# A change to a kernel

A Trainium2 kernel in raw Bass. Each change is traced through the code before it is run; then its result is given, and at the end why.

## The inputs

From the reference program:

~~~python
D_MODEL = 1024
BATCH = 1
SEQ = 512
DEPTH = 1
POOL_WINDOWS = (2, 4, 8, 16)
POOL_GROUPS = 4
POOL_GROUP_DIM = 128
POOL_WIDTH = POOL_GROUPS * POOL_GROUP_DIM
ATTN_HEADS = 8
ATTN_HEAD_DIM = 128
ATTN_WIDTH = ATTN_HEADS * ATTN_HEAD_DIM
KV_DIM = ATTN_HEAD_DIM
IDX_HEADS = 4
IDX_DIM = 64
TOPK_MAX = 256
Q_BLOCK = 128
N_BUCKETS = 32
MAX_DISTANCE = 128
N_MEM = 256
MEM_HEADS = 4
MEM_HEAD_DIM = 128
MEM_WIDTH = MEM_HEADS * MEM_HEAD_DIM
D_FF = -(-8 * D_MODEL // (3 * 256)) * 256
EPS = 1e-6
IN_SPLITS = (POOL_WIDTH, ATTN_WIDTH, KV_DIM, KV_DIM, IDX_HEADS * IDX_DIM, IDX_DIM, IDX_HEADS, D_MODEL, D_MODEL)
IN_WIDTH = sum(IN_SPLITS)
DEPTH_2 = 2
HEAD_DIM = 64
ATTN_WIDTH_2 = D_MODEL
N_Q_HEADS = ATTN_WIDTH_2 // HEAD_DIM
N_KV_HEADS = N_Q_HEADS // 4
Q_PER_KV = N_Q_HEADS // N_KV_HEADS
KV_WIDTH = N_KV_HEADS * HEAD_DIM
WINDOW = 128
ATTN_BLOCK = 128
D_INNER = D_MODEL
SSM_HEAD_DIM = 64
N_SSM_HEADS = D_INNER // SSM_HEAD_DIM
N_SSM_GROUPS = 2
D_STATE = 128
def setup_inputs(seed=0):
    out = dict(first_inputs(seed))
    for name, value in second_inputs(seed + 1).items():
        if name != "x":
            out[name + "_2"] = value
    return out
def setup_inputs(seed=0):
    import zlib
    import numpy as np
    out = dict(_drawn_inputs(seed))
    spreads = {}
    factors = {'norm_mix_post': 3.158,
     'pool_scale': 2.955,
     'norm_mem_pre': 3.69,
     'norm_mem_post': 3.562,
     'norm_ffn_pre': 3.335,
     'norm_ffn_post': 4.828,
     'conv_b_2': 7.653,
     'd_skip_2': 3.964,
     'ssm_norm_w_2': 24.552,
     'sinks_2': 4.912}
    for name, (base, spread) in spreads.items():
        noise = np.random.default_rng([zlib.crc32(name.encode()), seed]).standard_normal(out[name].shape)
        drawn = base * np.exp(spread * noise) if base else spread * noise
        out[name] = __import__('jax').numpy.asarray(drawn.astype(out[name].dtype))
    for name, factor in factors.items():
        out[name] = (out[name] * factor).astype(out[name].dtype)
    return out
~~~

## The kernel

This version passes the check below. Parts that the changes do not touch are left out, as marked.

~~~python
from contextlib import ExitStack
import numpy as np
import concourse.bass as bass
from concourse import mybir
F32 = mybir.dt.float32
F32R = mybir.dt.float32r
I32 = mybir.dt.int32
ALU = mybir.AluOpType
ACT = mybir.ActivationFunctionType
AX = mybir.AxisListType.X
P = 128
T = 512
NT = T // P
D = 1024
KD = D // P
BLOCKS = 8
RING = 4
# ... lines 18 to 24 left out
POOL_WINDOWS = (2, 4, 8, 16)
D_FF = 2816
# ... lines 27 to 29 left out
C_ID, C_ONE, C_CAUS, C_TRIL, C_DIST, C_HOT, C_INV, C_SLOPE = 0, 128, 256, 384, 512, 896, 1280, 1344
C_N = 1360
# ... lines 32 to 36 left out
    def __init__(self, sem, step=1):
        self.sem, self.step, self.n, self.at = sem, step, 0, {}
    def add(self, *key):
        self.n += self.step
        assert self.at.setdefault(key, self.n) == self.n, key
        return self.sem, self.step
# ... lines 43 to 46 left out
        return self
    matmul = transpose = activation = tensor_tensor = tensor_scalar = scalar_tensor_tensor = nothing
    tensor_copy = tensor_reduce = tensor_tensor_scan = reciprocal = max = match_replace = memset = nothing
    dma_start = wait_ge = then_inc = nothing
DMA_SIGNALS = ("par", "con", "lpar", "mem", "strip", "stored_rows", *(f"x{k}" for k in range(KD)),
# ... lines 52 to 58 stand in the diff
    "lo", "summed", "scaled", "step", "indexed", "chosen", "masked", "evened", "moved", "gated", "updated",
    "convolved", "decay", "chunked", "merged",
)
class Memory:
    def __init__(self, nc, ctx, ins, out):
        base = (nc.sbuf_base + 63) // 64 * 64
        def at(name, kb, shape, dt=F32):
            size = 4 * int(np.prod(shape[1:]))
            assert base + kb * KB + size <= nc.sbuf_top, (name, kb, size)
            return nc.alloc_sbuf_tensor_at(name, shape, dt, offset=base + int(kb * KB))
        self.ins, self.out = ins, out
        self.bank, self.unit = {}, {}
# ... lines 71 to 79 left out
        self.CON = at("CON", 104, [P, C_N])
# ... lines 81 to 85 left out
        Z = 111.5
        self.IDENT = self.CON[:, C_ID:C_ID + P]
        self.ONEC = self.CON[:, C_ONE:C_ONE + 1]
# ... lines 89 to 94 left out
        self.BH = at("BH", Z + 33, [P, KD, T], F32R)
        self.BL = at("BL", Z + 49, [P, KD, T], F32R)
        self.vF = at("vF", Z + 65, [P, T])
        self.qI = at("qI", Z + 67, [P, 2, T])
        self.kI = at("kI", Z + 71, [P, T])
        self.SC = {q: at(f"SC{q}", Z + a, [P, (q + 1) * P]) for q, a in ((1, 90), (2, 91), (3, 92.5))}
# ... lines 101 to 108 stand in the diff
        self.memX = at("memX", Z + 65, [P, KD, NM])
        self.MH = at("MH", Z + 33, [P, KD, NM], F32R)
        self.ML = at("ML", Z + 41, [P, KD, NM], F32R)
        self.kM = at("kM", Z + 0, [P, 4, NM])
        self.vM = at("vM", Z + 4, [P, 2, T])
# ... lines 114 to 146 left out
        self.ACV = at("ACV", Z + 57.5, [P, 2, T])
        self.TCV = at("TCV", Z + 61.5, [P, 2, T])
        self.vWF = at("vWF", Z + 65.5, [P, 2, T])
        self.DTW = at("DTW", Z + 72, [P, 4, T])
MASK_AT = [256, 0, 384, 768]
# ... lines 152 to 157 stand in the diff
    return t.unsqueeze(2).to_broadcast([P, n, w])
def low_by_gpsimd(m, u):
    return m.unit.get(("mixed", 3), 0) + 2 <= u <= m.unit.get(("a", KD - 1), 0) + 1
def split(m, s, u):
    return s["unit_low" if low_by_gpsimd(m, u) else "unit_split"](u)
def sync_program(e, m, s, n_units):
    for u in range(n_units):
        if u >= RING:
            e.wait_ge(*split(m, s, u - RING))
        e.dma_start(m.RAW[:, u % RING, :], m.ins["ws"][u]).then_inc(*s[f"raw{u % RING}"].add(u))
        if u < RING:
            for k in ((1,), (2, 3), (4, 5), (6, 7))[u]:
                e.dma_start(m.X[:, k, :], m.ins["x"][:, k, :]).then_inc(*s[f"x{k}"].add())
        if u == RING - 1:
            e.dma_start(m.CON[:, :], m.ins["con"]).then_inc(*s["con"].add())
            e.dma_start(m.LPARS[:, :, :], m.ins["lpar"]).then_inc(*s["lpar"].add())
    for k in range(KD):
        e.wait_ge(*s["copied"]("ln", 1, k))
        e.dma_start(m.out[:, k, :], m.X[:, k, :]).then_inc(*s["stored"].add(k))
    e.wait_ge(*s["stored"](KD - 1))
# ... lines 178 to 185 stand in the diff
            *s["unit_low"].add(u))
    e.wait_ge(*s["stored_rows"]())
    e.dma_start(m.STRIP[:, :, :], m.ins["scratch"].rearrange("h p c -> h (p c)")[:, 127:127 + P * 383]
                .rearrange("h (p c) -> p h c", c=383)[:, :, 0:256]).then_inc(*s["strip"].add())
    for L in range(2):
        e.wait_ge(*s["decay"](L))
        e.dma_start(m.ins["decays"][L], m.acF[0:16, :]).then_inc(*s["rates"].add(L))
        e.wait_ge(*s["rates"](L))
        def decays(c, g):
            if c or g:
                e.wait_ge(*s["exped"]("decays", L, c if g else c - 1, 1 - g))
            e.dma_start(m.A[:, :, :], m.ins["decays"][L, 8 * g:8 * g + 8, c * P:(c + 1) * P].partition_broadcast(P)).then_inc(
                *s["rates_spread"].add(L, c, g))
        def weights(c, t):
            e.wait_ge(*s["moved"]("winweight", L, c, t))
            e.dma_start(m.ins["weights"][L, c, t].rearrange("h q p -> (h q) p"), m.WROW[t][:, :]).then_inc(
                *s["weights"].add(L, c, t))
            e.wait_ge(*s["weights"](L, c, t))
            if c:
                e.wait_ge(*s["evened"]("win", L, c - 1, t))
            elif t:
                e.wait_ge(*s["turned"]("dt", L))
            for hh in range(2):
                i = e.dma_start(m.WSP[t][64 * hh:64 * hh + 64, :],
                                m.ins["weights"][L, c, t, hh].rearrange("q p -> (q p)").partition_broadcast(64))
# ... lines 211 to 218 left out
def tensor_program(e, m, s):
# ... lines 220 to 223 left out
    def free(b):
        if b in emptied:
            e.wait_ge(*emptied[b])
    def product(o, hi, lo, nk, key, ks=None, cols=P, more=False, need=None, parts="hl"):
        for k in ks or range(nk):
# ... lines 229 to 234 left out
            if "h" in parts:
                w = e.matmul(o, wh, hi(k), start=k == 0, stop=False, skip_group_check=True)
# ... lines 237 to 249 left out
    def dense(hi, lo, nk, key, reader, n=T, **how):
# ... lines 251 to 254 left out
    def group(hi, lo, nk, keys, reader, stage, between=None, before=None):
        m.bank.update((key, 2 + i) for i, key in enumerate(keys))
        for k in range(nk):
            if before:
                before(k)
            e.wait_ge(*s["hi"](*stage, k))
# ... lines 261 to 268 left out
            e.wait_ge(*s["lo"](*stage, k))
# ... lines 270 to 300 left out
    def shifted_total(L, k):
        e.wait_ge(*s["updated"]("z", L, k))
        first = k == KD - 2
# ... lines 304 to 307 left out
        if first:
            e.wait_ge(*s["summed"](("ln", L), k))
            free(7)
            src = m.SUMS
        else:
            w.then_inc(*s["total"].add("rest", L))
            emptied[6] = s["step"](("ln", L), "rest")
            e.wait_ge(*s["squared"](("ln", L), k))
            src = m.SQ[:, k % 2, :]
# ... lines 317 to 321 left out
    def shifted_spread(L):
        for b, c, made in ((6, 44, "root"), (7, 60, "offset")):
            e.wait_ge(*s["step"](("ln", L), made))
            free(b)
            for q in range(NT):
                w = mm(psum[b][:, q * P:(q + 1) * P], m.ST[:, c + q:c + q + 1].to_broadcast([P, P]), m.IDENT, q == 0, True)
            w.then_inc(*s["spread"].add(("ln", L), b))
            emptied[b] = s["step"]("offset", L, KD - 1)
    e.wait_ge(*s["zeros"]())
    for i in range(WARM):
        mm(psum[7][:, :], m.UP[:, 0, 0:P], m.UP[:, 0, 0:T], True, True)
    def mix_total():
        e.wait_ge(*s["con"]())
# ... lines 335 to 345 left out
    free(5)
# ... lines 347 to 350 left out
    def index_scores(q, heads=range(4)):
        keys = (q + 1) * P
        e.wait_ge(*s["scaled"]("qi", 1))
        e.wait_ge(*s["indexed"]("k"))
        for h in heads:
            half, b = slice(64 * (h % 2), 64 * (h % 2) + 64), 2 + h % 2
            free(b)
            mm(psum[b][:, 0:keys], m.qI[half, h // 2, q * P:(q + 1) * P], m.kI[half, 0:keys], True, True).then_inc(
                *s["scores"].add("index", q, h))
            emptied[b] = s["relu"](q, h)
    index_scores(1)
    for g in range(4):
        if g < 3:
            dense(A_hi, A_lo, KD, ("pool", g + 1), "scaled")
        if g == 0:
            free(4)
            mm(psum[4][0:8, 0:384], m.PAR[0:32, Q_TAB:Q_TAB + 8], m.CON[0:32, C_HOT:C_HOT + 384], True, True).then_inc(
                *s["rows"].add())
            emptied[4] = s["rowed"]()
    def poolgate(j):
        dense(A_hi, A_lo, KD, ("poolgate", j), "gated")
    def pool_part(j):
        dense(lambda k: m.BH[:, 4 + k, :], lambda k: m.BL[:, 4 + k, :], 4, ("a", j), "merged", more=j % 2 == 0,
# ... lines 374 to 393 stand in the diff
        t = h % 2
        e.wait_ge(*s["scaled"]("q", h))
        for q, (b, c, last) in ((0, (2, 0, 0)), (2, (2, 128, 1)), (1, (3, 0, 1)), (3, (4, 0, 1))):
            keys = (q + 1) * P
            if c == 0:
                free(b)
            w = mm(psum[b][:, c:c + keys], m.qC[:, t, q * P:(q + 1) * P], m.kT[:, 0:keys], c == 0, True)
# ... lines 401 to 404 left out
    def turn_probs(h):
        t = h % 2
        e.wait_ge(*s["evened"](h))
        for b, blocks in ((5, (0,)), (6, (1, 3)), (7, (2,))):
            free(b)
# ... lines 410 to 416 left out
    def weigh_values(h):
# ... lines 418 to 421 left out
        free(b)
# ... lines 423 to 426 left out
        emptied[b] = s["lo"]("att", h)
# ... lines 428 to 442 left out
    for j in range(KD):
        dense(lambda k: m.BH[:, k, :], lambda k: m.BL[:, k, :], KD, ("b", j), "updated",
              need=lambda k: e.wait_ge(*s["lo"]("att", k)))
# ... lines 446 to 453 left out
    for j in range(4):
        dense(lambda k: m.MH[:, k, :], lambda k: m.ML[:, k, :], KD, ("km", j), "scaled", n=NM,
              need=lambda k: e.wait_ge(*s["lo"]("memrows", k)))
# ... lines 457 to 463 left out
    def value_unit(v):
        u = place["block"] // BLOCKS
        e.wait_ge(*split(m, s, u))
        for kk in range(2):
            k = 2 * v + kk
            for t in range(2):
# ... lines 470 to 472 left out
                first = mm(o, m.MH[:, k, tk], m.WH[:, u % RING, w], k == 0, False)
                if kk == 0 and t == 0:
                    first.then_inc(*s["unit_read"].add(u - 1))
# ... lines 476 to 544 left out
    for j in range(KD):
        dense(lambda k: m.DH[:, k, :], lambda k: m.DL[:, k, :], KF, ("down", j), "copied",
              need=lambda k: e.wait_ge(*s["lo"]("d", k)))
# ... lines 548 to 551 left out
    for L in range(2):
# ... lines 553 to 582 left out
        def win_logits(c, t):
            e.wait_ge(*s["copied"]("qw", L, c, t))
            for q in (1, 2, 3, 0):
                for hh in range(2):
# ... lines 587 to 592 left out
                    if q in (2, 0):
                        w.then_inc(*s["scores"].add("win", L, c, t, hh, b))
# ... lines 595 to 597 left out
        def win_turn(c, t):
            for hh in range(2):
                pw = [m.PW[hh][:, WIN_AT[q]:WIN_AT[q] + (256 if q else P)] for q in range(NT)]
                e.wait_ge(*s["exped"]("win", L, c, t, hh))
                for kb in range(NT):
# ... lines 603 to 608 left out
                    if kb % 2:
                        w.then_inc(*s["turned"].add("win", L, c, t, hh, b))
# ... lines 611 to 617 left out
        def win_values(c, t):
# ... lines 619 to 628 left out
            w.then_inc(*s["values"].add("win", L, c, t))
# ... lines 630 to 732 left out
        def shift():
            e.wait_ge(*s["summed"]("z", L, KD - 3))
            free(6)
            mm(psum[6][:, :], m.CON[:, C_ONE:C_ONE + P], m.SUMS[:, :], True, True).then_inc(*s["total"].add("shift", L))
            emptied[6] = s["rstd"]("shift", L)
        for j, at, between in ((KD - 2, 4, shift), (KD - 1, 2 * KD - 4, lambda: shifted_total(L, KD - 2))):
# ... lines 739 to 752 left out
def scalar_program(e, m, s, n_units):
    fed = [0]
    def feed(last):
        for u in range(fed[0], min(last + 1, n_units)):
            e.wait_ge(*s[f"raw{u % RING}"](u))
            if u >= RING:
                e.wait_ge(*s["unit_read"](u - RING))
            e.activation(m.WH[:, u % RING, :], m.RAW[:, u % RING, :], ACT.Copy).then_inc(*s["unit_hi"].add(u))
        fed[0] = max(fed[0], last + 1)
    def bank(*key):
        return m.psum[m.bank[key]][:, :]
    def copy(o, src, signal, *key, scale=1.0):
        e.activation(o, src, ACT.Copy, scale=scale).then_inc(*s[signal].add(*key))
    def square(key, k, src, nt=NT):
# ... lines 767 to 770 left out
        e.activation(o, src, ACT.Square).then_inc(*s["squared"].add(key, k))
    def rstd(key, slot, nt=NT):
        e.wait_ge(*s["spread"](key))
        copy(m.RSTD[:, slot, 0:nt * P], m.psum[6][:, 0:nt * P], "rstd", key)
    def tanh(o, src, *key, scale=0.5):
        e.activation(o, src, ACT.Tanh, scale=scale).then_inc(*s["tanhed"].add(*key))
    def feed_group(first, k):
        if k % 2:
            feed(first + 3 + k // 2)
    def x_group(stage, gain, update, first):
        for k in range(KD):
            e.wait_ge(*s["updated"]("x", update, k))
            copy(m.AH[:, k, :], m.X[:, k, :], "hi", stage, k, scale=gain(k))
            square(stage, k, m.X[:, k, :])
            feed_group(first, k)
    def project(stage, Y, j):
        e.wait_ge(*s["tile"](stage, j))
        square(stage, j, bank(stage, j))
        copy(Y[:, j, :], bank(stage, j), "copied", stage, j)
    e.dma_start(m.PAR[:, :], m.ins["par"]).then_inc(*s["par"].add())
    e.dma_start(m.X[:, 0, :], m.ins["x"][:, 0, :]).then_inc(*s["x0"].add())
    e.wait_ge(*s["par"]())
    for k in range(KD):
# ... lines 794 to 796 left out
        copy(m.AH[:, k, :], m.X[:, k, :], "hi", "mix", k, scale=m.PAR[:, Q_MIXPRE + k:Q_MIXPRE + k + 1])
# ... lines 798 to 802 left out
    copy(m.vTM[:, :, :].rearrange("p a b -> p (a b)"), m.psum[5][:, :], "copied", "v")
    def relus(q, heads=range(4)):
        for h in heads:
            b = 2 + h % 2
            e.wait_ge(*s["scores"]("index", q, h))
            if h > 1:
                e.wait_ge(*s["indexed"](q, h - 2))
            elif q > 1:
                e.wait_ge(*s["indexed"](q - 1, h + 2))
            keys = (q + 1) * P
# ... lines 813 to 820 stand in the diff
            copy(m.ROW[0:8, :], m.psum[4][0:8, 0:384], "rowed")
    def pool_gate(j):
        feed(m.unit["poolgate", j] + 3)
        e.wait_ge(*s["gated"]("poolgate", j))
# ... lines 825 to 843 stand in the diff
            pr = m.PR[:, t, MASK_AT[q]:MASK_AT[q] + (q + 1) * P]
            e.wait_ge(*s["step"]("max", h, q))
            e.activation(pr, pr, ACT.Exp, bias=m.ST[:, 4 * t + q:4 * t + q + 1],
                         accum_out=m.ST[:, 8 + 4 * t + q:9 + 4 * t + q]).then_inc(*s["exped"].add("att", h, q))
        feed(m.unit["q", h] + 3)
    def probs_out(h):
        for b, c, n in ((5, TURN_AT[0], 512), (7, TURN_AT[2], 256)):
            e.wait_ge(*s["turned"]("att", h, b))
            copy(m.PT[:, h % 2, c:c + n], m.psum[b][:, 0:n], "copied", "pt", h, b)
    def att_hi(h):
        e.wait_ge(*s["values"]("att", h))
        copy(m.BH[:, h, :], bank("att", h), "hi", "att", h)
# ... lines 856 to 870 left out
    e.wait_ge(*s["lo"]("att", 7))
    e.dma_start(m.memX[:, :, :], m.ins["mem"]).then_inc(*s["mem"].add())
# ... lines 873 to 875 left out
    for k in range(KD):
        e.wait_ge(*s["step"]("merge", k))
        copy(m.AH[:, k, :], m.G[:, k, :], "hi", "merged", k, scale=0.5)
        if k > 5:
            feed(m.unit["b", KD - 1] + k - 3)
    first = m.unit["out", 0] - 3
    e.wait_ge(*s["mem"]())
    for k in range(KD):
        copy(m.MH[:, k, :], m.memX[:, k, :], "hi", "memrows", k, scale=m.PAR[:, Q_MEMKV + k:Q_MEMKV + k + 1])
        if k == 3:
            feed(first + 4)
    feed(first + 5)
    for k in range(KD):
        square("memrows", k, m.memX[:, k, :], nt=2)
    feed(first + 6)
# ... lines 891 to 946 left out
    def d_hi(j):
        e.wait_ge(*s["scaled"]("up", j))
# ... lines 949 to 965 left out
    for L in range(2):
# ... lines 967 to 1029 left out
        def win_probs_out(c, t):
            for hh in range(2):
                for b, c0, n in ((2 + 2 * hh, 0, 512), (3 + 2 * hh, 512, 384)):
                    e.wait_ge(*s["turned"]("win", L, c, t, hh, b))
# ... lines 1034 to 1067 left out
        def out_hi(k):
            src = m.ATT[:, k, :] if k < KD else m.XS[:, k - KD, :]
# ... lines 1070 to 1072 left out
        for j in range(KD):
# ... lines 1074 to 1081 left out
            elif j == 0:
                e.wait_ge(*s["chunk"]("y", L, NT - 1, 0))
                e.wait_ge(*s["evened"]("win", L, NT - 1, 0))
# ... lines 1085 to 1090 left out
        first = m.unit["zs", L, KD - 1] + 1
# ... lines 1092 to 1116 left out
def vector_program(e, m, s, n_units):
    ST = m.ST
    fed = [0]
    def feed(last):
        for u in range(fed[0], min(last + 1, n_units)):
            j = u % RING
            if low_by_gpsimd(m, u):
                continue
            e.wait_ge(*s["unit_hi"](u))
            e.tensor_tensor(m.WL[:, j, :], m.RAW[:, j, :], m.WH[:, j, :].bitcast(F32), ALU.subtract).then_inc(
                *s["unit_split"].add(u))
        fed[0] = max(fed[0], last + 1)
# ... lines 1129 to 1132 left out
    def bank(*key):
        return m.psum[m.bank[key]][:, :]
    def stt(o, a, c, b, op0, op1):
        return e.scalar_tensor_tensor(out=o, in0=a, scalar=c, in1=b, op0=op0, op1=op1)
    def step(*key):
        return s["step"].add(*key)
    def after(*key):
        e.wait_ge(*s["step"](*key))
    def low(o, src, hi, *key, scale=1.0):
        e.wait_ge(*s["hi"](*key))
        stt(o, src, scale, hi.bitcast(F32), ALU.mult, ALU.subtract).then_inc(*s["lo"].add(*key))
# ... lines 1144 to 1156 left out
    def root(key, v, r, t, u):
# ... lines 1158 to 1162 left out
        stt(t, t, -1.0, v, ALU.mult, ALU.mult).then_inc(*step(key, "error"))
# ... lines 1164 to 1168 left out
        stt(r, t, 1.875, r, ALU.add, ALU.mult).then_inc(*step(key, "near root"))
# ... lines 1170 to 1172 left out
        stt(t, t, -0.5, v, ALU.mult, ALU.mult).then_inc(*step(key, "half"))
        after(key, "half")
        stt(r, t, 1.5, r, ALU.add, ALU.mult).then_inc(*step(key, "root"))
    def scaled(o, src, *key, by=R0):
        e.wait_ge(*s["tile"](*key))
        e.tensor_tensor(o, src, by, ALU.mult).then_inc(*s["scaled"].add(*key))
    def update(stage, Y, gain, k):
        stt(Y[:, k, :], Y[:, k, :], m.PAR[:, gain + k:gain + k + 1], m.psum[6][:, :], ALU.mult, ALU.mult).then_inc(*step("y", stage, k))
# ... lines 1181 to 1186 left out
    def x_group(stage, base, before, Y, gain, first):
        e.wait_ge(*s["spread"](before))
        update(before, Y, gain, 0)
        for k in range(KD):
# ... lines 1191 to 1195 left out
            feed_group(first, k)
        inverse_root(stage, 0, EPS1)
        feed(first + 6)
# ... lines 1199 to 1213 left out
    e.tensor_scalar(m.wTM[:, :], m.psum[2][:, 0:16], 1.0 / 16, None, ALU.mult, ALU.bypass).then_inc(*s["indexed"].add("w"))
    e.tensor_copy(m.kI[64:128, :], m.kI[0:64, :]).then_inc(*s["indexed"].add("k"))
    e.wait_ge(*s["con"]())
    e.tensor_copy(m.MSK[:, MASK_AT[0]:MASK_AT[0] + P], m.CON[:, C_CAUS:C_CAUS + P]).then_inc(*step("mask", 0))
    def index_scores(q, heads=range(4)):
        keys, SC = (q + 1) * P, m.SC[q]
        e.wait_ge(*s["indexed"]("w"))
        for h in heads:
            w = m.wTM[:, q * 4 + h:q * 4 + h + 1]
            rl = m.RL[:, h % 2, 0:keys]
            e.wait_ge(*s["relu"](q, h))
            if h == 0:
                i = e.tensor_scalar(SC[:, 0:keys], rl, w, None, ALU.mult, ALU.bypass)
            else:
                e.wait_ge(*s["indexed"](q, h - 1))
                i = stt(SC[:, 0:keys], rl, w, SC[:, 0:keys], ALU.mult, ALU.add)
            i.then_inc(*s["indexed"].add(q, h))
        if h < 3:
            return
        e.wait_ge(*s["indexed"](q, 3))
        e.tensor_tensor(SC[:, keys - P:keys], SC[:, keys - P:keys], m.CON[:, C_CAUS:C_CAUS + P], ALU.add).then_inc(
            *s["chosen"].add(q, -1))
    chosen = [0]
    def choose(n):
        for i in range(chosen[0], min(chosen[0] + n, 48)):
            q, r = 1 + i // 16, i % 16
            keys, SC = (q + 1) * P, m.SC[q]
            e.wait_ge(*s["chosen"](q, r - 1))
            e.max(m.T8[:, :], SC[:, 0:keys]).then_inc(*step("eight", q, r))
            after("eight", q, r)
            e.match_replace(SC[:, 0:keys], m.T8[:, :], SC[:, 0:keys], TAKEN).then_inc(*s["chosen"].add(q, r))
            if r == 15:
                e.wait_ge(*s["chosen"](q, 15))
                e.tensor_scalar(m.MSK[:, MASK_AT[q]:MASK_AT[q] + keys], SC[:, 0:keys], -2e38, NEG, ALU.is_gt,
# ... lines 1248 to 1274 stand in the diff
            e.wait_ge(*s["tanhed"]("poolgate", j - 2))
        e.tensor_tensor(m.SQ[:, j % 2, :], bank("poolgate", j), R0, ALU.mult).then_inc(*s["gated"].add("poolgate", j))
    def pool_part(j):
        e.wait_ge(*s["tanhed"]("poolgate", j))
# ... lines 1279 to 1311 stand in the diff
        if h > 1:
            e.wait_ge(*s["turned"]("att", h - 2, 7))
        for b, c, n in ((2, MASK_AT[0], T), (3, MASK_AT[1], 256), (4, MASK_AT[3], T)):
            e.wait_ge(*s["scores"]("att", h, b))
            stt(m.PR[:, t, c:c + n], m.psum[b][:, 0:n], ATT_SCALE, m.MSK[:, c:c + n], ALU.mult, ALU.add).then_inc(
# ... lines 1317 to 1319 left out
        e.tensor_tensor(near, near, m.STRIP[:, h:h + 1, :].to_broadcast([P, 3, 256]), ALU.add)
# ... lines 1321 to 1328 left out
    def normalise(h):
# ... lines 1330 to 1334 left out
        for q in range(NT):
            pr = m.PR[:, t, MASK_AT[q]:MASK_AT[q] + (q + 1) * P]
            i = e.tensor_scalar(pr, pr, den[:, q:q + 1], None, ALU.mult, ALU.bypass)
# ... lines 1338 to 1341 left out
    def att_lo(h):
        low(m.BL[:, h, :], bank("att", h), m.BH[:, h, :], "att", h)
# ... lines 1344 to 1349 left out
    def merge(j):
# ... lines 1351 to 1353 left out
        stt(sq, sq, 1.0, bank("b", j), ALU.add, ALU.mult).then_inc(*s["updated"].add("b", j))
        e.wait_ge(*s["updated"]("b", j))
        e.tensor_tensor(m.G[:, j, :], m.G[:, j, :], sq, ALU.add).then_inc(*step("merge", j))
    def merged_lo(k):
        low(m.AL[:, k, :], m.G[:, k, :], m.AH[:, k, :], "merged", k, scale=0.5)
# ... lines 1359 to 1389 left out
    first = m.unit["out", 0] - 3
# ... lines 1391 to 1412 left out
    def mem_logits(h):
# ... lines 1414 to 1420 left out
        e.tensor_scalar(mx, mx, ATT_SCALE, None, ALU.mult, ALU.bypass).then_inc(*step("memmax", h))
# ... lines 1422 to 1441 left out
    for t in range(2):
        e.wait_ge(*s["tile"]("vm", t))
        e.tensor_scalar(m.vM[:, t, :], bank("vm", t), ST[:, 48 + t:49 + t], None, ALU.mult, ALU.bypass).then_inc(
# ... lines 1445 to 1471 left out
    def up(j):
        hg = m.HG[:, j % 2, :]
        e.wait_ge(*s["tanhed"]("gate", j))
        stt(hg, m.SQ[:, j % 2, :], 1.0, hg, ALU.add, ALU.mult).then_inc(*step("swish", j))
# ... lines 1476 to 1481 left out
        e.wait_ge(*s["scaled"]("up", j))
        low(m.DL[:, j, :], hg, m.DH[:, j, :], "d", j, scale=0.5)
        feed(m.unit["up", j] + 3 if j > 1 else m.unit["gate", 0] + 4)
    def layer_parameters():
        e.wait_ge(*s["lpar"]())
        for L in range(2):
# ... lines 1488 to 1491 left out
            e.tensor_scalar(sinks, sinks, -8.0, None, ALU.mult, ALU.bypass).then_inc(*step("lp", L))
# ... lines 1493 to 1511 left out
    for L in range(2):
# ... lines 1513 to 1525 left out
        def conv_out(j):
            dst = m.XS[:, j, :] if j < 8 else (m.bF[:, j - 8, :] if j < 10 else m.cF[:, j - 10, :])
            e.wait_ge(*s["tanhed"]("conv", L, j))
            stt(dst, m.TCV[:, j % 2, :], 1.0, m.ACV[:, j % 2, :], ALU.add, ALU.mult).then_inc(*step("conv", L, j))
        v, e1, u, t1 = (m.DTW[0:16, i, :] for i in range(4))
        dt, a16 = m.dtF[0:16, :], ST[0:16, 56:57]
        def decay_steps(n):
            if n == 0:
                stt(e1, v, -1.0, v, ALU.mult, ALU.max).then_inc(*step("abs", L))
                e.wait_ge(*s["exped"]("a", L))
                e.tensor_scalar(a16, a16, -1.0, None, ALU.mult, ALU.bypass).then_inc(*step("a", L))
            elif n == 1:
                e.wait_ge(*s["exped"]("dt", L))
                e.tensor_scalar(u, e1, 1.0, None, ALU.add, ALU.bypass).then_inc(*step("one more", L))
            elif n == 2:
                after("one more", L)
                e.tensor_scalar(t1, u, -1.0, None, ALU.add, ALU.bypass).then_inc(*step("rounded", L))
                after("rounded", L)
                e.tensor_tensor(e1, e1, t1, ALU.subtract).then_inc(*step("rest", L))
# ... lines 1545 to 1548 left out
            elif n == 3:
# ... lines 1550 to 1552 left out
                stt(dt, v, 0.0, e1, ALU.max, ALU.add).then_inc(*step("softplus", L))
                after("softplus", L)
                e.tensor_scalar(v, dt, a16, None, ALU.mult, ALU.bypass).then_inc(*step("rate", L))
            elif n == 4:
                after("rate", L)
                e.wait_ge(*s["ones"]())
# ... lines 1559 to 1566 left out
        for j in range(1, 12):
# ... lines 1568 to 1581 left out
            if j == 1:
                e.wait_ge(*s["tile"]("dt", L))
                e.tensor_scalar(v, bank("dt", L)[0:16, :], LP[0:16, L_DTB:L_DTB + 1], None, ALU.add, ALU.bypass).then_inc(
# ... lines 1585 to 1593 left out
            if j == 8:
# ... lines 1595 to 1598 left out
                e.tensor_tensor(m.TM[:, 3, :], m.TM[:, 2, :], m.TM[:, 1, :], ALU.subtract).then_inc(*step("end", L))
# ... lines 1600 to 1602 left out
        def chunk_begin(c):
            e.wait_ge(*s["chunk"]("cb", L, c))
            e.tensor_tensor(m.CBT[:, :, :], bank("cb", L, c)[:, 0:256].rearrange("p (g l) -> p g l", g=2),
                            m.CON[:, C_TRIL:C_TRIL + P].unsqueeze(1).to_broadcast([P, 2, P]), ALU.mult).then_inc(
# ... lines 1607 to 1612 left out
        def win_logits(c, t, hh):
            z, hc, b = 12 * (2 * t + hh), (c * 2 + t) * 2 + hh, 2 + 2 * hh
            PW, slope, mx = m.PW[hh], m.CON[:, C_SLOPE + hc:C_SLOPE + hc + 1], ST[:, z:z + 4]
            e.wait_ge(*s["scores"]("win", L, c, t, hh, b))
# ... lines 1617 to 1620 left out
            e.wait_ge(*s["scores"]("win", L, c, t, hh, b + 1))
            stt(PW[:, 512:896], m.CON[:, C_DIST:C_DIST + 384], slope, m.psum[b + 1][:, 0:384], ALU.mult, ALU.add).then_inc(
                *s["masked"].add("win", L, c, t, hh, b + 1))
            e.wait_ge(*s["masked"]("win", L, c, t, hh, b + 1))
# ... lines 1625 to 1629 left out
        def win_weights(c, t):
            pair = ST[:, 24 * t:24 * t + 24].rearrange("p (h a) -> p h a", h=2)
            den = pair[:, :, 4:8]
            e.wait_ge(*s["exped"]("win", L, c, t, 1))
# ... lines 1634 to 1652 left out
        def win_gate(c, t):
            e.wait_ge(*s["tanhed"]("za", L, c, t))
            if c or t:
                e.wait_ge(*s["gated"]("win", L, c if t else c - 1, 1 - t))
            stt(m.SQ[:, 1, :], m.SQ[:, 0, :], 1.0, bank("za", L, c, t), ALU.add, ALU.mult).then_inc(
                *s["gated"].add("za", L, c, t))
        def win_out(c, t):
            e.wait_ge(*s["values"]("win", L, c, t))
            e.wait_ge(*s["gated"]("za", L, c, t))
            stt(m.ATT[:, c * 2 + t, :], m.psum[6][:, :], 0.5, m.SQ[:, 1, :], ALU.mult, ALU.mult).then_inc(
# ... lines 1663 to 1667 left out
        def win_even(c, t):
            att = m.ATT[:, c * 2 + t, :]
            e.wait_ge(*s["weights_spread"](L, c, t, 1))
            e.wait_ge(*s["gated"]("win", L, c, t))
            e.tensor_tensor(att, att, m.WSP[t][:, :], ALU.mult).then_inc(*s["evened"].add("win", L, c, t))
# ... lines 1673 to 1725 left out
        def gain(k, slot):
            y = m.XS[:, k, :]
            stt(y, y, LP[:, L_NORM + k:L_NORM + k + 1], m.RSTD[:, slot, :], ALU.mult, ALU.mult).then_inc(*step("gain", L, k))
# ... lines 1729 to 1731 left out
        for j in range(KD):
# ... lines 1733 to 1748 left out
            stt(m.TCV[:, j % 2, :], m.ACV[:, j % 2, :], 1.0, bank("zs", L, j), ALU.add, ALU.mult).then_inc(
                *s["gated"].add("zs", L, j))
            e.wait_ge(*s["gated"]("zs", L, j))
            stt(y, y, 0.5, m.TCV[:, j % 2, :], ALU.mult, ALU.mult).then_inc(*step("ssm y", L, j))
# ... lines 1753 to 1759 left out
        first = m.unit["zs", L, KD - 1] + 1
# ... lines 1761 to 1773 left out
        for j in range(KD - 2):
# ... lines 1775 to 1779 left out
            stt(m.X[:, j, :], m.X[:, j, :], ALPHA, bank("z", L, j), ALU.mult, ALU.add).then_inc(*s["updated"].add("z", L, j))
# ... lines 1781 to 1788 left out
        for j in (KD - 2, KD - 1):
            stt(m.X[:, j, :], m.X[:, j, :], ALPHA, R0, ALU.mult, ALU.subtract).then_inc(*step("short", L, j))
        feed(last + 4)
        for j in range(KD - 2):
            e.tensor_tensor(m.X[:, j, :], m.X[:, j, :], R0, ALU.subtract).then_inc(*step("centred", L, j))
# ... lines 1794 to 1807 left out
        e.wait_ge(*s["total"]("rest", L))
        e.tensor_scalar(d, m.psum[6][:, 0:NT], 1.0 / D, None, ALU.mult, ALU.bypass).then_inc(*step(key, "rest"))
        after(key, "rest")
        e.tensor_tensor(t, d, d, ALU.mult).then_inc(*step(key, "rest squared"))
        after(key, "rest squared")
        e.tensor_scalar(t, t, -EPS2, None, ALU.add, ALU.bypass).then_inc(*step(key, "less eps"))
        e.wait_ge(*s["total"](key))
        after(key, "less eps")
        stt(v, m.psum[7][:, 0:NT], 1.0 / D, t, ALU.mult, ALU.subtract).then_inc(*step(key, "v"))
# ... lines 1817 to 1821 left out
        for j in range(KD + 1):
            if j < KD:
# ... lines 1824 to 1828 left out
                e.tensor_tensor(x, x, m.psum[7][:, :], ALU.subtract).then_inc(*step("offset", L, j))
            if L == 0 and j:
                low(m.AL[:, j - 1, :], m.X[:, j - 1, :], m.AH[:, j - 1, :], "layer", 1, j - 1)
                feed_group(m.unit["z", 0, KD - 1] + 1, j - 1)
def build(nc, ins, out, n_units):
    ctx = ExitStack()
    with ctx:
        s = {n: Signal(ctx.enter_context(nc.semaphore(f"s_{n}")), 16 if n in DMA_SIGNALS else 1) for n in SIGNALS}
        m = Memory(nc, ctx, ins, out)
# ... lines 1838 to 1849 left out
def _units(blocks):
    res = []
    for a in range(0, len(blocks), BLOCKS):
        u = np.zeros((P, BLOCKS, P), np.float32)
        for j, b in enumerate(blocks[a:a + BLOCKS]):
# ... lines 1855 to 1859 left out
def _stream(w):
    s = []
    win = w["w_in"]
    c = np.cumsum([0, 512, 1024, 128, 128, 256, 64, 4, 1024, 1024])
    cut = lambda m, a, b: m[:, a:b]
    pool, q, k, v, qi, kiw, gp, ga = (cut(win, c[0], c[1]), cut(win, c[1], c[2]), cut(win, c[2], c[3]),
                                     cut(win, c[3], c[4]), cut(win, c[4], c[5]), cut(win, c[5], c[7]),
                                     cut(win, c[7], c[8]), cut(win, c[8], c[9]))
    flat = lambda t: [b for col in t for b in col]
    add = lambda t: s.extend(_units(flat(t)))
    each = lambda t: [s.extend(_units(col)) for col in t]
    add_group = lambda t: s.extend(_units([col[k] for k in range(len(t[0])) for col in t]))
    add_group(_tiles(np.concatenate([kiw, np.zeros((D, P - 68), np.float32), qi, k], axis=1)))
# ... lines 1873 to 1885 stand in the diff
    for i in range(8):
        each([tb[i], *ta[i + 2:i + 3]])
    to = _tiles(w["w_out"])
    add_group(to[:4])
    each(to[4:])
    kv = w["w_kv_mem"]
    each(_tiles(kv[:, :512]))
# ... lines 1893 to 1899 left out
    tg, tu = _tiles(w["w_gate_up"][:, :D_FF]), _tiles(w["w_gate_up"][:, D_FF:])
    add_group([tg[0], tu[0], tg[1], tu[1]])
    for i in range(2, KF):
        each([tg[i], tu[i]])
    each(_tiles(w["w_down"]))
    for L in range(2):
# ... lines 1906 to 1911 left out
        each(_tiles(dt))
        each(_tiles(k))
        each(_tiles(v))
        each(tx[4:])
        tq, tz = _tiles(heads(q)), _tiles(heads(za))
        for i in range(8):
            each([tq[i]])
            if i % 2:
                each([tz[i - 1], tz[i]])
        each(_tiles(zs))
        wa = wo[:D].reshape(16, 64, D)[HEADS].reshape(D, D)
        ta, ts = _tiles(wa), _tiles(wo[D:])
        add_group([ta[0], ta[1]])
        add_group([ts[0], ts[1]])
        each([a + b for a, b in zip(ta[2:], ts[2:])])
    return np.stack(s)
def _constants():
    import math
    con = np.zeros((P, C_N), np.float32)
    i, j = np.arange(P)[:, None], np.arange(P)[None, :]
    con[:, C_ID:C_ID + P] = i == j
    con[:, C_ONE:C_ONE + P] = 1.0
    con[:, C_CAUS:C_CAUS + P] = np.where(j > i, NEG, 0.0)
    con[:, C_TRIL:C_TRIL + P] = i <= j
    d = i - np.arange(256)[None, :] + P
    con[:, C_DIST:C_DIST + 256] = np.where((d >= 0) & (d < P), d, 1e30)
# ... lines 1938 to 1946 left out
    for g, win in enumerate(POOL_WINDOWS):
# ... lines 1948 to 1971 left out
def kernel(**inputs):
# ... lines 1973 to 1980 left out
    ins = {n: nc.dram_tensor(f"{n}_dram", a.shape, F32, kind="ExternalInput").ap() for n, a in arrays.items()}
    ins["scratch"] = nc.dram_tensor("bias_rows", (8, P, 384), F32, kind="Internal").ap()
    ins["weights"] = nc.dram_tensor("weight_rows", (2, NT, 2, 2, NT, P), F32, kind="Internal").ap()
    ins["decays"] = nc.dram_tensor("decay_rows", (2, 16, T), F32, kind="Internal").ap()
# ... lines 1985 to 1989 left out
~~~

## The check

Each version is built for the chip and then run in the instruction-level simulator with its race detector on. The run must end, and the outputs must be finite and agree with the reference within bounds. A version can fail by a data race, a semaphore race, a deadlock, NaN or inf, wrong values, a read of memory that it has not written, or a refusal by the build. The simulator fills memory that was never written with NaN and refuses most reads of bytes that still belong to an earlier tile.

## Change 1, to the kernel above

~~~diff
--- before.py
+++ after.py
@@ -52,7 +52,7 @@
                *(f"raw{j}" for j in range(RING)), "rates", "rates_spread", "weights", "weights_spread", "stored")
 SIGNALS = (
     *DMA_SIGNALS,
-    "ones", "zeros",
+    "ones", "zeros", "pooling",
     "unit_hi", "unit_split", "unit_low",
     "unit_read", "tile", "total", "spread", "turned", "scores", "values", "rows", "chunk",
     "hi", "squared", "rstd", "copied", "relu", "rowed", "exped", "tanhed", "conv_begun",
@@ -101,8 +101,8 @@
         self.RL = at("RL", Z + 75, [P, 2, T])
         self.wTM = at("wTM", Z + 79, [P, NT * 4])
         self.T8 = at("T8", Z + 79.25, [P, 8])
-        self.UP = at("UP", Z + 80, [P, 3, T + 16])
-        self.ROW = at("ROW", Z + 87, [P, 384])
+        self.UP = at("UP", Z + 79.375, [P, 5, T + 16])
+        self.ROW = at("ROW", Z + 65, [P, 384])
         self.qC = at("qC", Z + 65, [P, 2, T])
         self.PR = at("PR", Z + 69, [P, 2, 1536])
         self.PT = at("PT", Z + 81, [P, 2, 1280])
@@ -152,6 +152,7 @@
 TURN_AT = [0, 512, 1024, 896]
 WIN_AT = [768, 0, 256, 512]
 ATT_SCALE = 128.0 ** -0.5
+POOLED = [2, 4, 2, 4]
 def by_head(t):
     return t.rearrange("p (h d) -> p h d", d=64)
 def over(t, n, w):
@@ -178,8 +179,41 @@
 def gpsimd_program(e, m, s, n_units):
     e.memset(m.UP[:, 0, 0:T], 0.0).then_inc(*s["zeros"].add())
     e.memset(m.ONES[:, :], 1.0).then_inc(*s["ones"].add())
-    e.wait_ge(*s["rowed"]())
-    e.dma_start(m.ins["scratch"], m.ROW[0:8, :].unsqueeze(1).to_broadcast([8, P, 384])).then_inc(*s["stored_rows"].add())
+    def pool(g, win):
+        U, d = m.UP[:, g % 2, :], 1
+        e.wait_ge(*s["scaled"]("pool", g))
+        src, free = U, ((2, 3), (3, 4))[g % 2]
+        while d < win:
+            o = free[(d.bit_length() - 1) % 2]
+            dst = m.UP[:, o, :]
+            e.tensor_tensor(dst[:, N0:N1], src[:, N0:N1], src[:, N0 - d:N1 - d], ALU.add).then_inc(
+                *s["pooling"].add("sum", g, d))
+            e.wait_ge(*s["pooling"]("sum", g, d))
+            src = dst
+            d *= 2
+        head = m.UP[:, free[(d.bit_length() - 1) % 2], N0:N0 + 16]
+        e.tensor_tensor(head, src[:, N0:N0 + 16], m.CON[:, C_INV + 16 * g:C_INV + 16 * g + 16], ALU.mult).then_inc(
+            *s["pooling"].add("first", g))
+        e.wait_ge(*s["pooling"]("first", g))
+        e.tensor_scalar(src[:, N0:N1], src[:, N0:N1], 1.0 / win, None, ALU.mult, ALU.bypass).then_inc(
+            *s["pooling"].add("mean", g))
+        e.wait_ge(*s["pooling"]("mean", g))
+        e.tensor_tensor(src[:, N0:N1], src[:, N0:N1], U[:, N0:N1], ALU.subtract).then_inc(*s["pooling"].add("rest", g))
+        e.wait_ge(*s["pooling"]("rest", g))
+        e.tensor_tensor(src[:, N0:N0 + 16], head, U[:, N0:N0 + 16], ALU.subtract).then_inc(*s["pooling"].add("pooled", g))
+    N0, N1 = 16, T + 16
+    e.wait_ge(*s["step"]("up"))
+    e.wait_ge(*s["con"]())
+    for g, win in enumerate(POOL_WINDOWS):
+        if g:
+            e.wait_ge(*s["pooling"]("pooled", g - 1))
+        if g > 1:
+            e.wait_ge(*s["lo"]("pooled", g - 2))
+        pool(g, win)
+        if g == 0:
+            e.wait_ge(*s["rowed"]())
+            e.dma_start(m.ins["scratch"], m.ROW[0:8, :].unsqueeze(1).to_broadcast([8, P, 384])).then_inc(
+                *s["stored_rows"].add())
     for u in range(m.unit.get(("mixed", 3), 0) + 2, m.unit.get(("a", KD - 1), 0) + 1 + 1):
         e.wait_ge(*s["unit_hi"](u))
         e.tensor_tensor(m.WL[:, u % RING, :], m.RAW[:, u % RING, :], m.WH[:, u % RING, :].bitcast(F32), ALU.subtract).then_inc(
@@ -374,20 +408,19 @@
               need=lambda k: e.wait_ge(*s["lo"]("mixed", k)))
     poolgate(0)
     index_scores(2, (0, 1))
+    poolgate(1)
+    index_scores(2, (2, 3))
     for g in range(4):
         e.wait_ge(*s["lo"]("pooled", g))
         dense(lambda k: m.BH[:, g, :], lambda k: m.BL[:, g, :], 1, ("mixed", g), "lo", more=g < 3)
-    index_scores(2, (2, 3))
-    poolgate(1)
     index_scores(3, (0, 1))
-    pool_part(0)
-    pool_part(1)
+    poolgate(2)
     index_scores(3, (2, 3))
-    for j in range(2, KD, 2):
-        poolgate(j)
-        poolgate(j + 1)
+    for j in range(0, KD, 2):
         pool_part(j)
         pool_part(j + 1)
+        for i in range(j + 3, min(j + 5, KD)):
+            poolgate(i)
     def query(h):
         dense(A_hi, A_lo, KD, ("q", h), "scaled")
     def logits(h):
@@ -813,8 +846,8 @@
             e.activation(m.RL[:, h % 2, 0:keys], m.psum[b][:, 0:keys], ACT.Relu).then_inc(*s["relu"].add(q, h))
     relus(1)
     for g in range(4):
-        e.wait_ge(*s["step"]("pooled", g))
-        copy(m.BH[:, g, :], m.UP[:, 1 + g % 2, 16:T + 16], "hi", "pooled", g)
+        e.wait_ge(*s["pooling"]("pooled", g))
+        copy(m.BH[:, g, :], m.UP[:, POOLED[g], 16:T + 16], "hi", "pooled", g)
         feed(m.unit["pool", g] + 4)
         if g == 0:
             e.wait_ge(*s["rows"]())
@@ -825,19 +858,19 @@
         tanh(m.G[:, j, :], m.SQ[:, j % 2, :], "poolgate", j)
     pool_gate(0)
     relus(2, (0, 1))
+    pool_gate(1)
+    relus(2, (2, 3))
+    feed(m.unit["poolgate", 1] + 4)
     for g in range(4):
         e.wait_ge(*s["tile"]("mixed", g))
         copy(m.BH[:, 4 + g, :], bank("mixed", g), "hi", "mixed", g, scale=m.PAR[:, Q_PSCALE + g:Q_PSCALE + g + 1])
-    relus(2, (2, 3))
-    feed(m.unit["mixed", 3] + 3)
-    pool_gate(1)
     relus(3, (0, 1))
-    feed(m.unit["a", 0] + 3)
+    pool_gate(2)
     relus(3, (2, 3))
-    for j in range(2, KD):
-        pool_gate(j)
-        if j % 2:
-            feed(m.unit["a", j] + 3)
+    for j in range(0, KD, 2):
+        feed(m.unit["a", j] + 3)
+        for i in range(j + 3, min(j + 5, KD)):
+            pool_gate(i)
     def exponents(h):
         t = h % 2
         for q in (1, 2, 3, 0):
@@ -1248,27 +1281,20 @@
                                 ALU.mult).then_inc(*step("mask", q))
         chosen[0] += n
     index_scores(1)
-    N0, N1 = 16, T + 16
     e.memset(m.UP[:, :, 0:16], 0.0).then_inc(*step("up"))
-    after("up")
-    for g, win in enumerate(POOL_WINDOWS):
-        U, src, dst, d = m.UP[:, 0, :], m.UP[:, 0, :], m.UP[:, 1, :], 1
-        scaled(U[:, N0:N1], bank("pool", g), "pool", g)
+    def pooled_lo(g):
+        low(m.BL[:, g, :], m.UP[:, POOLED[g], 16:T + 16], m.BH[:, g, :], "pooled", g)
+    for g in range(4):
+        if g > 1:
+            e.wait_ge(*s["pooling"]("pooled", g - 2))
+        scaled(m.UP[:, g % 2, 16:T + 16], bank("pool", g), "pool", g)
         feed(m.unit["pool", g] + 3)
-        e.wait_ge(*s["scaled"]("pool", g))
-        while d < win:
-            e.tensor_tensor(dst[:, N0:N1], src[:, N0:N1], src[:, N0 - d:N1 - d], ALU.add).then_inc(*step("window", g, d))
-            after("window", g, d)
-            src, dst = dst, (m.UP[:, 2, :] if d in (1, 4) else m.UP[:, 1, :])
-            d *= 2
-        e.tensor_tensor(dst[:, N0:N0 + 16], src[:, N0:N0 + 16], m.CON[:, C_INV + 16 * g:C_INV + 16 * g + 16],
-                        ALU.mult).then_inc(*step("first", g))
-        after("first", g)
-        stt(src[:, N0:N1], src[:, N0:N1], 1.0 / win, U[:, N0:N1], ALU.mult, ALU.subtract).then_inc(*step("mean", g))
-        after("mean", g)
-        e.tensor_tensor(src[:, N0:N0 + 16], dst[:, N0:N0 + 16], U[:, N0:N0 + 16], ALU.subtract).then_inc(*step("pooled", g))
-        after("pooled", g)
-        low(m.BL[:, g, :], src[:, N0:N1], m.BH[:, g, :], "pooled", g)
+        if g > 1:
+            pooled_lo(g - 1)
+        choose((2, 2, 3, 2)[g])
+        if g == 0:
+            pooled_lo(0)
+            choose(1)
     def pool_gate(j):
         e.wait_ge(*s["tile"]("poolgate", j))
         if j > 1:
@@ -1279,33 +1305,37 @@
         e.wait_ge(*s["tile"]("a", j))
         stt(m.G[:, j, :], m.G[:, j, :], 1.0, bank("a", j), ALU.add, ALU.mult).then_inc(*s["merged"].add("a", j))
     pool_gate(0)
+    feed(m.unit["poolgate", 1] + 2)
     index_scores(2, (0, 1))
+    choose(2)
+    pooled_lo(3)
+    pool_gate(1)
+    index_scores(2, (2, 3))
     choose(1)
     for g in range(4):
         low(m.BL[:, 4 + g, :], bank("mixed", g), m.BH[:, 4 + g, :], "mixed", g,
             scale=m.PAR[:, Q_PSCALE + g:Q_PSCALE + g + 1])
-    choose(1)
-    index_scores(2, (2, 3))
-    choose(2)
-    pool_gate(1)
     index_scores(3, (0, 1))
     choose(2)
-    pool_part(0)
-    pool_part(1)
+    pool_gate(2)
     index_scores(3, (2, 3))
-    for j in range(2, KD, 2):
-        choose(4)
-        pool_gate(j)
-        choose(4)
-        pool_gate(j + 1)
-        choose(2)
+    choose(1)
+    for j in range(0, KD, 2):
         pool_part(j)
         choose(1)
         pool_part(j + 1)
+        for i in range(j + 3, min(j + 5, KD)):
+            choose(4)
+            pool_gate(i)
+    choose(1)
+    e.wait_ge(*s["stored_rows"]())
+    scaled(m.qC[:, 0, :], bank("q", 0), "q", 0)
     choose(48)
+    after("mask", 3)
     e.wait_ge(*s["strip"]())
     def query(h):
-        scaled(m.qC[:, h % 2, :], bank("q", h), "q", h)
+        if h:
+            scaled(m.qC[:, h % 2, :], bank("q", h), "q", h)
         feed(m.unit["q", h] + 2)
     def masks(h):
         t = h % 2
@@ -1873,13 +1903,12 @@
     each(_tiles(v))
     each(_tiles(pool))
     tg, ta = _tiles(gp), _tiles(w["w_proj_pool"])
-    each([tg[0]])
+    each(tg[:2])
     s.extend(_units([w["pool_w"][g] for g in range(4)]))
-    each([tg[1]])
-    add(ta[:2])
-    for i in range(2, KD, 2):
-        each([tg[i], tg[i + 1]])
+    each(tg[2:3])
+    for i in range(0, KD, 2):
         add(ta[i:i + 2])
+        each(tg[i + 3:i + 5])
     each(_tiles(q))
     ta, tb = _tiles(ga), _tiles(w["w_proj_attn"])
     each([ta[0], ta[1]])
~~~

### Trace

1. The hunks in order.
- A signal "pooling" is added.
- UP grows to 5 rows at Z+79.375, and ROW moves to Z+65.
- POOLED gives the result rows.
- The pool windows move from the vector queue to gpsimd, which then issues the ROW DMA.
- The tensor, scalar and vector queues reorder poolgate, mixed, index and pool_part.
- Query 0's scaling moves ahead of choose(48), behind a stored_rows wait. `after("mask", 3)` is new.
- The weight stream is reordered.

2. Space. UP takes 5*528*4 = 10560 bytes = 10.3125 KiB, so it spans Z+79.375 to Z+89.6875. T8 ends at Z+79.28125 and SC1 starts at Z+90, so both neighbours are clear. ROW takes 1.5 KiB and spans Z+65 to Z+66.5. It lies over vF (65 to 67) and qC row 0 (65 to 67) but below qI (67). UP sits under PR row 1 (75 to 81) and PT (81 to 91). The addresses of STRIP, G and MSK are left out.

3. Does ROW overwrite a live vF? The scalar queue writes ROW after `copy(m.vTM..., m.psum[5]...)`, which evacuates the transposes of vF. Its exact wait is left out, but the copy consumes their results. On the other side, `e.wait_ge(*s["stored_rows"]())` stands before the vector queue writes qC row 0. The Trainium skill's DMA page says the full increment means all the data has landed, and stored_rows steps by 16. Both sides are ordered.

4. Rows used by `pool`, by hand.
- g=0, free (2,3): d=1 writes row 2; d becomes 2; head is free[1]=3; result 2.
- g=1, free (3,4): rows 3, 4; d=4 makes head 3; result 4.
- g=2, free (2,3): rows 2, 3, 2; d=8 makes head 3; result 2.
- g=3, free (3,4): rows 3, 4, 3, 4; d=16 makes head 3; result 4.

POOLED = [2,4,2,4] agrees, and head never equals src.

5. Are the pool operations ordered and initialised? Every sum, "first", "mean" and "rest" is followed by a wait on its own key, and the next group waits for "pooled" g-1. That meets the skill's GPSIMD warning about consecutive Pool instructions. Shifted reads reach down to column 16-8 = 8. Columns 0:16 of all five rows are zeroed by the vector memset, and gpsimd waits for step "up". C_INV is covered by the con wait. head is taken from the unscaled src before the in-place multiply by 1/win, so the arithmetic equals the old one up to rounding. All operands are SBUF float32, legal on gpsimd.

6. Could a result row be overwritten while it is being read? g=2 rewrites row 2 after `s["lo"]("pooled", 0)`. `low` itself waits for "hi", so the scalar read is finished too. g=3 rewrites row 4 after lo pooled 1. Input rows 0 and 1 are rewritten by the vector queue at g=2 and g=3 after pooled 0 and pooled 1, when gpsimd has finished with U. Row 0's warm-up reads precede index_scores(1), hence "up" and the scaling.

7. Weight order. Let pool 0 be unit p. The stream gives pg0 p+4, pg1 p+5, mixed p+6, pg2 p+7, a0/a1 p+8, pg3 p+9, pg4 p+10, a2/a3 p+11, pg5 p+12, pg6 p+13, a4/a5 p+14, pg7 p+15, a6/a7 p+16, q0 p+17. The tensor loop at j=0 does parts 0, 1 then gates 3, 4; at j=2 parts 2, 3 then gates 5, 6; at j=4 parts 4, 5 then gate 7; at j=6 parts 6, 7 only. `tg[i + 3:i + 5]` yields the same, the last slice being empty. The orders match.

8. Who makes each low half? gpsimd takes mixed+2 = p+8 through a7+1 = p+17. The vector queue reaches p+3, p+4, p+5, p+6 in the pool loop and p+7 by `feed(m.unit["poolgate", 1] + 2)`. No unit is missing, and `split` chooses the semaphore by the same rule.

9. Does the pool loop form a cycle? Vector g=1 feeds p+4, needing scalar g=0 past pooled 0, which needs scaled 0, already issued. Vector g=2 needs scalar g=1 past pooled 1, whose input was scaled before. Vector g=3 needs pooled 1 and then unit_hi(p+6), after pooled 2; gpsimd pool 2 needs lo pooled 0, issued at g=0, and scaled 2. gpsimd pool 3 needs lo pooled 1, issued at vector g=2. The rowed wait on gpsimd follows pool(0); scalar writes it after pooled 0 and the rows matmul. No cycle.

10. Scalar feeds afterwards. p+7 needs pg0 started; p+8 in pool_gate(1) needs pg1 started; p+9 needs mixed started, which needs lo pooled 0 and p+6. p+10 needs pg2 started, whose low p+7 the vector queue made. At j=0, p+11 needs a0 started, with p+8 from gpsimd; gate 3 feeds p+12, gate 4 p+13. At j=2, p+14 needs a2 started; gates 5 and 6 feed p+15 and p+16. At j=4, p+17 needs a4 started; gate 7 feeds p+18. At j=6, p+19 needs a6 started. Each demand is for a unit whose halves exist before it.

11. Gates and relus. relu(2,2) needs indexed(2,0), issued before vector pool_gate(1). relu(3,0) needs indexed(2,2), also earlier. Vector pool_gate(j) waits for tanhed j-2, and both queues run gates 0 to 7 in order, as do the parts. Banks 2 and 3 for index 3 are freed by relu(2,2) and relu(2,3), before scalar's mixed copies. These close.

12. choose counts: 2+1, 2, 3, 2 make 10; then 2, 1, 2, 1 make 16. So q=1 finishes, and q=2 starts after index_scores(2) is complete. i=32 comes after index_scores(3). After the loop the count is 41, and choose(48) completes 48, so the key ("mask", 3) exists. T8's reuse waits for chosen(q, r-1), and across q for chosen(q, 15).

13. Query 0 early: its tile needs p+17, fed by scalar at j=4 and lowered by gpsimd, neither of which needs choose(48). q1's low p+18 comes from the vector feed in query(0). Strip needs only the gpsimd loop. PR row 1 over UP row 0 and T8 follows hi pooled 3 and mask 3; PT over UP follows the attention chain, which the vector queue starts after pooled_lo(3).

14. Weighing. No printed place fails. The riskiest new access is gpsimd's rewriting of row 2 at g=2, closed by `e.wait_ge(*s["lo"]("pooled", g - 2))`; next is ROW under qC, closed by the stored_rows wait. What remains is the unseen addresses near Z+86 to Z+89.7. The forecast is a pass.

Verdict before the run: it passes the check (chance of passing: 86 in 100).

### Result

The version passed the check.

## Why change 1 passed

A near version failed with a data race:

~~~text
RaceCondition: Single-core race (core 0)
READ(MSK_66) without proper synchronization with prior op WRITE(MSK_66) which is DVE instruction #189, but this READ is only synchronized with DVE instructions through #188.
Prior Instruction I-11778 : DVE TensorScalarPtr wait:S[s_chosen]>=51 out=[dt.float32@MSK_66_set+768:[[1280, 128], [1, 512]]] in=[dt.float32@SC3_76_set:[[512, 128], [1, 512]], -200000000000000000000000000000000000000, -1000000000000000000000000000000] op0=AluOpType.is_gt reverse0=False op1=AluOpType.mult reverse1=False apply_transpose=False is_tensor_scalar_addr=False is_scalar_tensor_tensor=False is_tensor_tensor_scan=False negate_second_output=False  update:S[s_step]++1
[cut]
~~~

From that version to this one:

~~~diff
--- before.py
+++ after.py
@@ -1332,4 +1332,5 @@
     scaled(m.qC[:, 0, :], bank("q", 0), "q", 0)
     choose(48)
+    after("mask", 3)
     e.wait_ge(*s["strip"]())
     def query(h):
~~~

The weak point is the order between mask 3 and its first reader. `choose(48)` ends by writing `m.MSK[:, MASK_AT[q]:MASK_AT[q] + keys]` for q=3, columns 768 to 1279, on the vector queue. For head 0 the attention logits read `m.MSK[:, c:c + n]` with c = `MASK_AT[3]` and n = `T`, after waiting only for `s["scores"]("att", h, b)`.

Before the change, the tensor queue's wait for `scaled` q 0 covered that write, because the vector queue scaled q 0 after `choose(48)`. The scores therefore implied mask 3. The change issues `scaled(m.qC[:, 0, :], bank("q", 0), "q", 0)` first, so the scores no longer imply it. `after("mask", 3)` restores a wait on that write's own `step` increment.

The near version lacks only that line. Its message names the write at `MSK_66_set+768` as DVE instruction #189 and says the read is synchronized only through #188. The reading instruction is not printed; it is likely the bank 4 `stt` for head 0.

The deciding rule comes from the message: an earlier place on the same engine does not synchronize a read. The Trainium skill's VectorE page likewise says the DRAIN does not make a same-engine read-after-write safe. It also says one intervening DVE op removed the staleness it measured, so stale data on the chip is unclear. Not run.

The trace in hindsight. The passing forecast held, but the trace did not reach the main risk. Step 12 showed only that "the key ("mask", 3) exists", and step 13 used mask 3 for PR over T8; neither asked what ordered the MSK read once query 0's scaling moved. Step 14 ranked row 2 and ROW higher.

Step 13 is false in "Strip needs only the gpsimd loop": the STRIP DMA also waits for `s["stored_rows"]()`. No cycle follows.

The recounts agree: UP is 10560 bytes, the result rows are 2, 4, 2, 4, and choose reaches 16 and then 41.

Step 3 rested on left-out lines for vF's last read, and step 14 left unseen addresses open. The simulator pass settles both for the checker only.

To carry over. When an instruction moves ahead of others on its queue, list the later reads that its semaphore used to cover for those others, and check that each read is still covered by a wait or an explicit drain.
